# Two-layer transformer trunk mixing dilated, gated linear and retention attention

A Trainium2 kernel in Tile, and a series of changes to it. Each change is traced through the code, then its result is given.

The kernel runs 256 tokens of width 1024 through two layers; each has three attention branches, a gated merge, a residual layer norm and a gated feed-forward block. Weights arrive by DMA in 128 by 1024 units and are split into a high and a low fp32r part, and the large products add three matmuls per term in a PSUM bank. The main program issues the projections, while generators in `side`, stepped by `tick()`, issue the attention work of each branch on the tensor, vector, scalar and GpSimd engines. `Blocks` hands out fixed SBUF and PSUM tiles, with five one-bank `px` blocks for the generators. The clock model behind `settle` chooses when work is issued; dependencies tracked on each tile order the engines.

## The inputs

The reference program's inputs, by name, type and shape:

~~~text
x: float32 [1, 256, 1024]
w_in: float32 [2, 1024, 10768]
w_gla_a2: float32 [2, 16, 256]
b_gla_a: float32 [2, 256]
gla_norm_g: float32 [2, 512]
ret_norm_g: float32 [2, 512]
w_branch: float32 [2, 3, 512, 1024]
b_gate: float32 [2, 3072]
w_out: float32 [2, 1024, 1024]
ln1_g: float32 [2, 1024]
ln1_b: float32 [2, 1024]
w_ffn_gate: float32 [2, 1024, 2816]
w_ffn_up: float32 [2, 1024, 2816]
w_ffn_down: float32 [2, 2816, 1024]
ln2_g: float32 [2, 1024]
ln2_b: float32 [2, 1024]
~~~

## The kernel

This version passes the check below. Parts that the changes do not touch are left out, as marked.

~~~python
import math
from contextlib import ExitStack
import concourse.bass as bass
import concourse.tile as tile
from concourse import mybir
from concourse._compat import with_exitstack
F32 = mybir.dt.float32
F32R = mybir.dt.float32r
U32 = mybir.dt.uint32
AF = mybir.ActivationFunctionType
OP = mybir.AluOpType
AX = mybir.AxisListType
D = 1024
S = 256
L = 2
H = 4
FF = 2816
KT = D // 128
NPAIR = (FF - 512) // 256
ALPHA = (2 * L) ** 0.25
SCALE = 128 ** -0.5
NEG = -3.0e38
DIL = ((128, 1), (512, 4), (2048, 16))
NR = 24
N4 = 7
N2 = 10
STAGE = 6
AHEAD = 12
HOP = 150
OWN = 125
LAG = 2500
MARGIN = 2400
SHORT = 300
WARM = 7
READY = 500
CALM = 500
BACKLOG = 2500
SWITCH = 1500
SWAP = [(i + 16) % 32 for i in range(32)]
UNITS = 60 + 36 + 8 + 8 + 4 + 6 * NPAIR
COLS = {}
# ... lines 42 to 46 left out
NCONST = _n
@with_exitstack
def trunk(ctx: ExitStack, tc: tile.TileContext, wst, xt_in, x_in, cst, tri, pcol, wga, wa2, lnp, out):
    nc = tc.nc
    sb = ctx.enter_context(tc.tile_pool(name="sb", bufs=1))
    dram = ctx.enter_context(tc.tile_pool(name="dram", bufs=1, space=bass.MemoryType.DRAM))
    psp = ctx.enter_context(tc.tile_pool(name="ps", bufs=1, space=bass.MemoryType.PSUM))
    def T(shape, tag, bufs=1, dt=F32):
        return sb.tile(shape, dt, tag=tag, name=tag, bufs=bufs)
    clk = {"P": 0.0, "A": 0.0, "V": 0.0, "G": 0.0, "D": 0.0}
    written, used = {}, {}
    def span(ap):
        pitch = ap.ap[0][0]
        a = ap.offset % pitch
        return ap.tensor.name, a, a + 1 + sum((n - 1) * st for st, n in ap.ap[1:])
    def when(log, ap, e):
        name, a, b = span(ap)
        return max([t + (e != "P" and OWN if by == e else HOP) for x, y, t, by in log.get(name, ()) if x < b and a < y], default=0.0)
    def note(log, ap, t, e):
        name, a, b = span(ap)
        log[name] = [r for r in log.get(name, ()) if r[0] < a or r[1] > b] + [(a, b, t, e)]
    def size(ap):
        n = 1
        for d in ap.shape[1:]:
            n *= d
        return n
    def issue(e, out, ins, ns, after=0):
        t = max([clk[e]] + [when(written, a, e) for a in ins] +
                [when(w, a, None if e == "D" else e) - (OWN if e in "AVG" else 0) + (1000 if e == "D" else 0)
                 for w in (written, used) for a in out])
        clk[e] = t + ns
        for a in out:
            note(written, a, t + ns + after, e if not after else "D")
        for a in ins:
            note(used, a, t + ns, e)
    class Timed:
        def __init__(self, engine, key, rate, fixed):
            self.engine, self.key, self.rate, self.fixed = engine, key, rate, fixed
# ... lines 85 to 100 left out
    V = Timed(nc.vector, "V", 1.04, 65)
    A = Timed(nc.scalar, "A", 0.833, 110)
    G = Timed(nc.gpsimd, "G", 2.1, 450)
    act = A.activation
    stt = V.scalar_tensor_tensor
    ts = V.tensor_scalar
    def mm(out, lhsT, rhs, **k):
        issue("P", [out], [lhsT, rhs], size(out) * (4 if lhsT.dtype == F32 else 1) / 2.4 + 3)
        return nc.tensor.matmul(out, lhsT, rhs, **k)
    def transpose(out, in_):
        issue("P", [out], [in_], size(out) * 2 / 2.4 + 3)
        return nc.tensor.transpose(out, in_, ident)
    def dma(queue, out, in_, rows=128):
        issue("D", [out], [in_], size(out) * rows * 4 / 350, LAG if queue is nc.scalar else 2200)
        return queue.dma_start(out, in_)
    def settle(*aps, margin=MARGIN):
        while any(when(written, a, "P") + margin > clk["P"] for a in aps):
            yield
    class Blocks:
        def __init__(self, pool, n, cols, tag, dt=F32):
            self.free = [pool.tile([128, cols], dt, tag=f"{tag}{i}", name=f"{tag}{i}") for i in range(n)]
        def get(self, n=1):
            while len(self.free) < n:
                yield
            return [self.free.pop(0) for _ in range(n)]
        def main(self, n=1):
            left = 3000
            while len(self.free) < n:
                tick()
                left -= 1
                assert left, "blocks"
            return [self.free.pop(0) for _ in range(n)]
        def put(self, *ts_):
            self.free.extend(ts_)
    R = Blocks(sb, NR, 1024, "r", F32R)
    F4 = Blocks(sb, N4, 1040, "f4")
    F2 = Blocks(sb, N2, 512, "f2")
    PM = Blocks(psp, 3, 512, "pm")
    PS = Blocks(psp, 5, 512, "px")
# ... lines 140 to 142 left out
    def halves(u):
        return (slice(0, 512), slice(512, 1024)) if u == 0 else (slice(0, 1024),)
    def dma_next():
        u = state["dma"]
        if u < total:
            staged[u] = T([128, 1024], "stage", STAGE)
            for c in halves(u):
                if u == 0:
                    start_load(c.start // 512)
                dma(nc.sync, staged[u][:, c], wst[u][:, c])
            state["dma"] += 1
    def can_make():
        return state["made"] - state["freed"] < state["cap"] and len(R.free) >= 2
# ... lines 156 to 173 left out
    def make_lo():
        u = state["whole"]
        src = staged.pop(u)
        hi, lo = parts[u]
        for c in halves(u) if u else ():
            stt(lo[:, c], src[:, c], 1.0, hi[:, c].bitcast(F32), op0=OP.mult, op1=OP.subtract)
        state["whole"] += 1
        if state["dma"] < u + 1 + STAGE:
            dma_next()
    def touch(u):
        state["touched"] = max(state["touched"], u + 1)
        n = 0
        while state["whole"] <= u:
            if state["whole"] < state["made"]:
                make_lo()
            elif len(R.free) >= 2:
                make_hi()
            else:
                tick()
                n += 1
                assert n < 2000, "ring"
        return parts[u]
    def free(u):
        assert u == state["freed"]
        R.put(*parts.pop(u))
        state["freed"] += 1
    side = []
    def spawn(g):
        side.append(g)
    def tick():
        for g in list(side):
            try:
                next(g)
            except StopIteration:
                side.remove(g)
        need = state["touched"] + 2
        late = clk["P"] + (CALM if state["calm"] else BACKLOG)
        if state["whole"] < state["made"]:
            hi = parts[state["whole"]][0]
            if state["whole"] < need or max(clk["V"], when(written, hi, "V")) < late:
                make_lo()
        if state["made"] < min(total, state["touched"] + AHEAD, state["whole"] + 2) and can_make():
            u = state["made"]
            there = u in staged and when(written, staged[u], "A") < clk["P"] + READY
            if u < need or there and min(clk["A"], clk["V"] - SWITCH) < late:
                make_hi()
    done = set()
    OT = {}
    def await_(*keys):
        left = 3000
        while not all(k in done for k in keys):
            tick()
            left -= 1
            assert left, keys
    def until(*keys):
        while not all(k in done for k in keys):
            yield
    XH = T([128, KT, S], "xh", 1, F32R)
    XL = T([128, KT, S], "xl", 1, F32R)
    xts = [F2.main()[0] for _ in range(4)]
    PIECES = ((0, 1), (1, 2), (2, 4), (4, 6), (6, 8))
    def start_piece(i):
        a, b = PIECES[i]
        return a, b, xts[a // 2].rearrange("p (k t) -> p k t", k=2)[:, a % 2:a % 2 + b - a, :]
    def start_load(i):
        a, b, xs = start_piece(i)
        dma(nc.sync, xs, xt_in[:, a:b, :])
    def start_split(i):
        a, b, xs = start_piece(i)
        act(XH[:, a:b, :], xs, AF.Copy)
        stt(XL[:, a:b, :], xs, 1.0, XH[:, a:b, :].bitcast(F32), op0=OP.mult, op1=OP.subtract)
# ... lines 245 to 259 left out
    C = T([128, NCONST], "cst")
    PC = T([128, L, 32], "pcol")
    WA2 = C[32:49, COLS["dilc"][0]:COLS["dils"][1]].rearrange("p (l c) -> p l c", l=L)
    edec = T([128, 8], "edec")
    scr = {g: dram.tile([S, 520], F32, tag=f"scr{g}", name=f"scr{g}") for g in (1, 2)}
    xres = T([128, 2, D], "xres")
    GH = T([128, L, KT * 16], "gah", 1, F32R)
    GL = T([128, L, KT * 16], "gal", 1, F32R)
    hcol = T([128, L, 32], "hcol")
    TRI = T([128, 256], "tri", 1, F32R)
    def start_rest():
# ... lines 271 to 280 left out
        WGA = wg[:, 0:L * KT * 16].rearrange("p (l c) -> p l c", l=L)
# ... lines 282 to 295 left out
    def cs(name):
        a, b = COLS[name]
        return C[:, a:b]
# ... lines 299 to 305 left out
    def ln_params(l, which):
        g, b = F4.main(2)
        nc.scalar.dma_start(g[:, 0:D], lnp[l, 2 * which:2 * which + 1, :].partition_broadcast(128))
        nc.scalar.dma_start(b[:, 0:D], lnp[l, 2 * which + 1:2 * which + 2, :].partition_broadcast(128))
        return g, b
    def xh(k):
        return XH[:, k, :]
    def xl(k):
        return XL[:, k, :]
    def tokens(v, tt, dl):
        return v[:, tt * 128:tt * 128 + 128] if dl == 1 else v.rearrange("p (i c) -> p c i", c=2)[:, tt, :]
    def b_unit(u, i, n, lh, ll, tt, ps, dl=1):
        hi, lo = touch(u)
        for j in range(2):
            k = 2 * i + j
            a, b = tokens(lh(k), tt, dl), tokens(ll(k), tt, dl)
            wh, wl = hi[:, j * 512:j * 512 + 512], lo[:, j * 512:j * 512 + 512]
            mm(ps, a, wh, start=(k == 0), stop=False)
            mm(ps, a, wl, start=False, stop=False)
            mm(ps, b, wh, start=False, stop=(k == 2 * n - 1))
    def b_group(units, lh, ll, tt, ps, dl=1, last=False):
        n = len(units)
        for i, u in enumerate(units):
            b_unit(u, i, n, lh, ll, tt, ps, dl)
            if last:
                free(u)
            if i < n - 1:
                tick()
    def a_pair(units, rh, rl, ps):
        n = len(units)
        for a in range(2):
            for i, u in enumerate(units):
# ... lines 338 to 345 left out
                if a == 1:
                    free(u)
                if not (a == 1 and i == n - 1):
                    tick()
    base = [0]
    def take(n):
        r = list(range(base[0], base[0] + n))
        base[0] += n
        return r
    def ln_first(tt, c, ps, st):
        o = xres[:, tt, c * 512:c * 512 + 512]
        stt(o, o, ALPHA, ps, op0=OP.mult, op1=OP.add)
        V.bn_stats(st[:, c, :], o)
    def ln_rest(tt, st, gb, final):
# ... lines 360 to 378 left out
        for c in range(2):
            yield from settle(xres[:, tt, c * 512:c * 512 + 512], margin=SHORT)
            (pt,) = yield from PS.get()
            for j in range(4):
# ... lines 383 to 396 left out
        def times(x, name):
            x2 = x.rearrange("p (h t) -> p h t", h=2)
            V.tensor_mul(x2, x2, cs(name)[0:32].unsqueeze(1).to_broadcast([32, 2, S]))
# ... lines 400 to 403 left out
    def dil_group(l, g, dblk, m, den, outs):
# ... lines 405 to 409 left out
        if whole:
            P = (yield from F2.get()) + (yield from F4.get())
            O = P[1]
        else:
            P = yield from F2.get(2)
            (O,) = yield from F4.get()
            O2 = O.rearrange("p (t c) -> p t c", t=2)
            st = O2[:, :, 512:520]
        yield from settle(qb, kb)
        for tt in range(2):
            nb = tt + 1 if whole else 1
            n = 128 * nb
            b = yield from PS.get(nb)
            per = H // nb
            nm = T([128, H], "nm", 2)
            mt = m[tt][:, 0, :] if whole else st[:, tt, 0:H]
            dt = den[tt][:, 0, :] if whole else st[:, tt, H:2 * H]
            for h in range(H):
                o = b[h // per][:, (h % per) * n:(h % per) * n + n]
                if whole:
                    mm(o, qT[:, h, tt * 128:tt * 128 + 128], kT[:, h, 0:n], start=True, stop=True)
                else:
                    mm(o, tokens(qT[:, h, :], tt, 2), tokens(kT[:, h, :], tt, 2), start=True, stop=True)
            for h in range(H):
                o = b[h // per][:, (h % per) * n:(h % per) * n + n]
                V.tensor_tensor_reduce(
                    out=P[tt][:, h * n:h * n + n], in0=o, in1=mk[:, tt * 128:tt * 128 + n] if whole else mk,
                    op0=OP.add, op1=OP.max, scale=1.0, scalar=NEG, accum_out=mt[:, h:h + 1])
            PS.put(*b)
# ... lines 439 to 443 left out
        F4.put(qb, kb)
        for tt in (1, 0) if whole else (0, 1):
            nb = tt + 1 if whole else 1
            pts = []
            for i in range(nb):
                yield from settle(P[tt])
                (pt,) = yield from PS.get()
                for j in range(4):
# ... lines 452 to 454 left out
                if (tt + i) % 2:
                    act(s, pt, AF.Copy)
                else:
                    V.tensor_copy(s, pt)
                PS.put(pt)
                pts.append(s)
            if not (whole and tt):
                F2.put(P[tt])
            yield from until((l, "vd", g, tt))
            vd = dblk[g, 2]
            yield from settle(vd, *pts)
            (po,) = yield from PS.get()
            for h in range(H):
                for kt in range(nb):
                    c = h * nb + kt
                    v0 = (kt if whole else tt) * 512 + h * 128
                    mm(po[:, h * 128:h * 128 + 128], pts[c // 4][:, (c % 4) * 128:(c % 4) * 128 + 128],
                       vd[:, v0:v0 + 128], start=(kt == 0), stop=(kt == nb - 1))
            F2.put(*pts)
            if whole:
                act(O[:, tt * 512:tt * 512 + 512], po, AF.Copy)
            else:
                act(O2[:, tt, 0:512], po, AF.Copy)
            PS.put(po)
# ... lines 479 to 482 left out
        if not whole:
            yield from settle(scr[g])
            dma(nc.scalar, O2, scr[g].rearrange("(t p) d -> p t d", p=128))
        outs[g] = O
        done.add((l, "dil", g))
        if g == 2:
            yield from settle(outs[1], outs[2])
            for tt in range(2):
                dil_combine(tt, m, den, outs)
                yield
            yield from settle(outs[0])
            F4.put(outs[1], outs[2])
            yield from head_out(l, "oc", outs[0], None)
# ... lines 496 to 523 left out
    def gla_gates(l, E):
        (pg,) = yield from PS.get()
        for k in range(KT):
            o = pg[0:16, 0:S]
            gh, gl = GH[:, l, k * 16:k * 16 + 16], GL[:, l, k * 16:k * 16 + 16]
            mm(o, gh, xh(k), start=(k == 0), stop=False)
            mm(o, gh, xl(k), start=False, stop=False)
            mm(o, gl, xh(k), start=False, stop=(k == KT - 1))
        V.tensor_copy(gaT[0:16, :], pg[0:16, 0:S])
        PS.put(pg)
        yield from settle(gaT)
        la, sp, *es = yield from F2.get(5)
        for n, b in zip(("pos", "neg", "suf"), es):
            E[n] = b
        (pz,) = yield from PS.get()
        for tt in range(2):
            mm(pz[:, tt * 256:tt * 256 + 256], gaT[:, tt * 128:tt * 128 + 128], WA2[:, l, :], start=True, stop=True)
        nc.scalar.preload_act_table_set("natural_log_exp_and_others")
        clk["A"] += 1300
# ... lines 543 to 549 left out
        stt(lr[:, 512:1024], la, 1.0, lr[:, 0:512].bitcast(F32), op0=OP.mult, op1=OP.subtract)
        yield from settle(lr)
        for tt in range(2):
            (pb,) = yield from PS.get()
            c = slice(tt * 256, tt * 256 + 256)
            for i in range(2):
                for j in range(2):
                    r = lr[:, j * 512 + tt * 256:j * 512 + tt * 256 + 256]
                    mm(pb[:, i * 256:i * 256 + 256], TRI[:, i * 128:i * 128 + 128], r, start=(j == 0), stop=(j == 1))
            act(E["pos"][:, c], pb[:, 0:256], AF.Exp)
            act(E["neg"][:, c], pb[:, 0:256], AF.Exp, scale=-1.0)
# ... lines 561 to 564 left out
        for tt in range(2):
            for pr in range(2):
                mm(pd[:, pr * 4 + tt * 2:pr * 4 + tt * 2 + 2], la[:, tt * 256 + pr * 128:tt * 256 + pr * 128 + 128],
                   cs("chm"), start=True, stop=True)
        act(edec, pd[:, 0:8], AF.Exp)
        PS.put(pd)
# ... lines 571 to 573 left out
    def gla_all(l, E, pss, vb, sg):
        yield from until((l, "gates"))
        (qkb,) = yield from F4.get()
        (kdb,) = yield from F2.get()
        qk = qkb[:, 0:1024].rearrange("p (j t) -> p j t", j=4)
        attz = []
        for tt in range(2):
            yield from until((l, "gqk", tt))
            ps = pss.pop(tt)
            qs, az = yield from F2.get(2)
            attz.append(az)
            G.memset(az, 0.0)
            c = slice(tt * 256, tt * 256 + 256)
            stt(qs[:, 0:256], ps[:, 0:256], 0.125, E["pos"][:, c], op0=OP.mult, op1=OP.mult)
            V.tensor_mul(qs[:, 256:512], ps[:, 256:512], E["neg"][:, c])
            V.tensor_mul(kdb[:, c], ps[:, 256:512], E["suf"][:, c])
            PM.put(ps)
            yield from settle(qs)
            (pt,) = yield from PS.get()
            for j in range(4):
                transpose(pt[:, j * 128:j * 128 + 128], qs[:, j * 128:j * 128 + 128])
            act(qk[:, :, tt * 128:tt * 128 + 128], pt.rearrange("p (j t) -> p j t", j=4), AF.Copy)
            PS.put(pt)
            F2.put(qs)
            yield from settle(qkb)
            pa = yield from PS.get(2)
            for h in range(H):
                r0 = (h % 2) * 64
                c = (h // 2) * 128
                mm(pa[h % 2][:, c:c + 128], qk[r0:r0 + 64, 2 + h // 2, tt * 128:tt * 128 + 128],
                   qk[r0:r0 + 64, h // 2, tt * 128:tt * 128 + 128], start=True, stop=True)
            for e in range(2):
                V.copy_predicated(az[:, e * 256:e * 256 + 256].rearrange("p (h t) -> p h t", h=2),
                                          cs("cmask").bitcast(U32).unsqueeze(1).to_broadcast([128, 2, 128]),
                                          pa[e][:, 0:256].rearrange("p (h t) -> p h t", h=2))
            PS.put(*pa)
        F2.put(*[E[n] for n in ("pos", "neg", "suf")])
        yield from until((l, "gv", 0), (l, "gv", 1))
        val = vb[0][:, 0:1024].rearrange("p (t c) -> p t c", t=2)
        sblk = yield from F2.get(2)
        Ss = {n: sblk[n // 2][:, (n % 2) * 256:(n % 2) * 256 + 256].rearrange("p (r c) -> p r c", r=2)
              for n in range(1, 4)}
        for n in range(3):
            tt, r0 = n // 2, (n % 2) * 64
            yield from settle(kdb, vb[0])
            (pk,) = yield from PS.get()
            for pr in range(2):
                mm(pk[:, pr * 256:pr * 256 + 256],
                   kdb[r0:r0 + 64, tt * 256 + pr * 128:tt * 256 + pr * 128 + 128],
                   val[r0:r0 + 64, tt, pr * 256:pr * 256 + 256], start=True, stop=True)
            s = Ss[n + 1]
            for e in range(2):
                q0 = e * 64
                both = pk.rearrange("p (r c) -> p r c", r=2)[q0:q0 + 64, :, e * 128:e * 128 + 128]
                if n == 0:
                    act(s[q0:q0 + 64], both, AF.Copy)
                for pr in range(2):
                    src = pk[q0:q0 + 64, pr * 256 + e * 128:pr * 256 + e * 128 + 128]
                    if n:
                        stt(s[q0:q0 + 64, pr, :], Ss[n][q0:q0 + 64, pr, :],
                            edec[q0:q0 + 64, pr * 4 + n:pr * 4 + n + 1], src, op0=OP.mult, op1=OP.add)
            PS.put(pk)
            yield
        F2.put(kdb)
        yield from settle(*sblk)
        for tt in range(2):
            po = yield from PS.get(2)
            oh = [po[h % 2][:, (h // 2) * 128:(h // 2) * 128 + 128] for h in range(H)]
            for h in range(H):
                o = oh[h]
                a0 = ((h % 2) * 2 + h // 2) * 128
                mm(o, attz[tt][:, a0:a0 + 128], val[:, tt, h * 128:h * 128 + 128], start=True, stop=True,
                   skip_group_check=True)
                for c in range(2):
                    n = 2 * tt + c
                    if n == 0:
                        continue
                    r0 = (h % 2) * 64
                    mm(o[c * 64:c * 64 + 64, :], qk[r0:r0 + 64, h // 2, n * 64:n * 64 + 64],
                       Ss[n][r0:r0 + 64, h // 2, :], start=False, stop=True, skip_group_check=True)
            ss = T([128, H], "gss", 2)
            jk = T([128, 128], "junk")
            for h in range(H):
                act(jk, oh[h], AF.Square, accum_out=ss[:, h:h + 1])
            ts(ss, ss, 1.0 / 128, 1e-6, op0=OP.mult, op1=OP.add)
            rs = T([128, H], "grs", 2)
            G.tensor_tensor(rs, ss, half, op=OP.pow)
            for h in range(H):
                g = sg[:, tt * 512 + h * 128:tt * 512 + h * 128 + 128]
                stt(g, oh[h], rs[:, h:h + 1], g, op0=OP.mult, op1=OP.mult)
            PS.put(*po)
            F2.put(attz[tt])
            yield
        F4.put(qkb, vb[0])
        F2.put(*sblk)
        yield from settle(sg)
        yield from head_out(l, "oa", sg, 24)
    def ret_all(l, pss, vb, sg):
        yield from until((l, "rqk", 0))
        (qkb,) = yield from F4.get()
        (db,) = yield from F2.get()
        qk = qkb[:, 0:1024].rearrange("p (j t) -> p j t", j=4)
        kd = db[:, 0:256]
        qd = db[:, 256:512].rearrange("p (j t) -> p j t", j=2)
        ats = []
        for tt in range(2):
            yield from until((l, "rqk", tt))
            ps = pss.pop(tt)
            p8 = ps.rearrange("p (h d) -> p h d", h=8)
            b1, b2 = yield from F2.get(2)
            rot = b1.rearrange("p (h d) -> p h d", h=8)
            t2 = b2.rearrange("p (h d) -> p h d", h=8)
            ct = cs("retc")[:, tt * 64:tt * 64 + 64].unsqueeze(1)
            sn = cs("rets")[:, tt * 64:tt * 64 + 64].unsqueeze(1)
            V.tensor_mul(rot, p8, ct.to_broadcast([128, 8, 64]))
            V.tensor_mul(t2[:, :, 0:32], p8[:, :, 32:64], sn[:, :, 0:32].to_broadcast([128, 8, 32]))
# ... lines 690 to 692 left out
            if tt == 0:
                V.tensor_mul(kd.rearrange("p (h d) -> p h d", h=H), rot[:, 4:8, :],
                                     cs("kdec").unsqueeze(2).to_broadcast([128, H, 64]))
            else:
                V.tensor_mul(t2[:, 0:4, :], rot[:, 0:4, :],
                                     cs("qdec").unsqueeze(2).to_broadcast([128, H, 64]))
            yield from settle(b1, b2)
            (pt,) = yield from PS.get()
            for j in range(4):
                transpose(pt[:, j * 128:j * 128 + 128], b1[:, j * 128:j * 128 + 128])
            act(qk[:, :, tt * 128:tt * 128 + 128], pt.rearrange("p (j t) -> p j t", j=4), AF.Copy)
            if tt == 1:
                (pt2,) = yield from PS.get()
                for j in range(2):
                    transpose(pt2[:, j * 128:j * 128 + 128], b2[:, j * 128:j * 128 + 128])
                act(qd, pt2[:, 0:256].rearrange("p (j t) -> p j t", j=2), AF.Copy)
                PS.put(pt2)
            PS.put(pt)
            F2.put(b1, b2)
            yield from settle(qkb)
            pa = yield from PS.get(2)
            for h in range(H):
                r0 = (h % 2) * 64
                c = (h // 2) * 128
                mm(pa[h % 2][:, c:c + 128], qk[r0:r0 + 64, 2 + h // 2, tt * 128:tt * 128 + 128],
                   qk[r0:r0 + 64, h // 2, tt * 128:tt * 128 + 128], start=True, stop=True)
            (at,) = yield from F2.get()
            for e in range(2):
                c = slice(e * 256, e * 256 + 256)
                V.tensor_mul(at[:, c], pa[e][:, 0:256], cs("dmat")[:, c])
            PS.put(*pa)
            ats.append(at)
        F4.put(qkb)
        yield from until((l, "rv", 0), (l, "rv", 1))
        val = vb[0][:, 0:1024].rearrange("p (t c) -> p t c", t=2)
        yield from settle(db, vb[0])
        (pk,) = yield from PS.get()
        for pr in range(2):
            mm(pk[:, pr * 256:pr * 256 + 256], kd[:, pr * 128:pr * 128 + 128], val[:, 0, pr * 256:pr * 256 + 256],
               start=True, stop=True)
        (sblk,) = yield from F2.get()
        s = sblk[:, 0:256].rearrange("p (r c) -> p r c", r=2)
        for e in range(2):
            q0 = e * 64
            act(s[q0:q0 + 64, :, :], pk.rearrange("p (r c) -> p r c", r=2)[q0:q0 + 64, :, e * 128:e * 128 + 128], AF.Copy)
        PS.put(pk)
        for tt in range(2):
            yield from settle(sblk, ats[tt], vb[0])
            po = yield from PS.get(2)
            oh = [po[h % 2][:, (h // 2) * 128:(h // 2) * 128 + 128] for h in range(H)]
            for h in range(H):
                o = oh[h]
                a0 = ((h % 2) * 2 + h // 2) * 128
                r0 = (h % 2) * 64
                mm(o, ats[tt][:, a0:a0 + 128], val[:, tt, h * 128:h * 128 + 128], start=True, stop=(tt == 0))
                if tt:
                    mm(o, qd[r0:r0 + 64, h // 2, :], s[r0:r0 + 64, h // 2, :], start=False, stop=True)
            st = T([128, H, 6], "rst", 2)
            mv = T([128, H, 2], "rmv", 2)
            for h in range(H):
                V.bn_stats(st[:, h, :], oh[h])
            for h in range(H):
                V.bn_aggr(mv[:, h, :], st[:, h, :])
            ve = T([128, H], "rve", 2)
            ts(ve, mv[:, :, 1], 1e-5, None, op0=OP.add)
            rs = T([128, H], "rrs", 2)
            G.tensor_tensor(rs, ve, half, op=OP.pow)
            on = ats[tt]
            for h in range(H):
                ts(on[:, h * 128:h * 128 + 128], oh[h], mv[:, h, 0:1], rs[:, h:h + 1],
                   op0=OP.subtract, op1=OP.mult)
            PS.put(*po)
            g = sg[:, tt * 512:tt * 512 + 512]
            V.tensor_mul(g, g, on)
            F2.put(on)
            yield
        F4.put(vb[0])
        F2.put(db, sblk)
        yield from settle(sg)
        yield from head_out(l, "ob", sg, 28)
    def head_out(l, key, o, col):
        OH, OL = OT[l, key] = yield from R.get(2)
        for hp in range(2):
            (pt,) = yield from PS.get()
            for e in range(2):
                for tt in range(2):
                    c = tt * 512 + (2 * hp + e) * 128
                    transpose(pt[:, e * 256 + tt * 128:e * 256 + tt * 128 + 128], o[:, c:c + 128])
            if col is None:
                oh = OH[:, hp * 512:hp * 512 + 512]
                act(oh, pt, AF.Copy)
                stt(OL[:, hp * 512:hp * 512 + 512], pt, 1.0, oh.bitcast(F32), op0=OP.mult, op1=OP.subtract)
            else:
                for e in range(2):
                    h = 2 * hp + e
                    oh = OH[:, h * 256:h * 256 + 256]
                    g = hcol[:, l, col + h:col + h + 1]
                    act(oh, pt[:, e * 256:e * 256 + 256], AF.Copy, scale=g)
                    stt(OL[:, h * 256:h * 256 + 256], pt[:, e * 256:e * 256 + 256], g, oh.bitcast(F32),
                        op0=OP.mult, op1=OP.subtract)
            PS.put(pt)
# ... lines 794 to 796 left out
    for l in range(L):
# ... lines 798 to 801 left out
        dblk = {}
        def chunk(dl=1, frees=True):
            us = take(4)
            for tt in range(2):
                ps = PM.main()[0]
                b_group(us, xh, xl, tt, ps, dl, tt == 1 and frees)
                yield tt, ps
                tick()
        def value(g, tt, ps):
            if (g, 2) not in dblk:
                dblk[g, 2] = F4.main()[0]
            act(dblk[g, 2][:, tt * 512:tt * 512 + 512], ps, AF.Copy)
            PM.put(ps)
            done.add((l, "vd", g, tt))
        sgs = {}
        def gate(b, tt, ps, pool=PM):
            if b not in sgs:
                sgs[b] = F4.main()[0]
            o = sgs[b][:, tt * 512:tt * 512 + 512]
            act(o, ps, AF.Tanh, scale=0.5)
            stt(o, o, 1.0, ps, op0=OP.add, op1=OP.mult)
            pool.put(ps)
        us = take(8)
        if l == 0:
            pss = [PM.main(2), PS.main(2)]
            for i in range(4):
                for w in range(2):
                    for tt in range(2):
                        b_unit(us[2 * i + w], i, 4, xh, xl, tt, pss[w][tt])
                        tick()
                    free(us[2 * i + w])
            F2.put(*xts)
            spawn(start_rest())
            for tt in range(2):
                value(0, tt, pss[0][tt])
                gate(0, tt, pss[1][tt], PS)
        else:
            for tt in range(2):
                pss = PM.main(2)
                for i in range(4):
                    for w in range(2):
                        b_unit(us[2 * i + w], i, 4, xh, xl, tt, pss[w])
                        if tt:
                            free(us[2 * i + w])
                        if i < 3 or w == 0:
                            tick()
# ... lines 848 to 850 left out
        for g in range(3):
# ... lines 852 to 854 left out
            for which in range(2):
                for hp in range(2):
                    us = take(2)
                    ps = PM.main()[0]
                    a_pair(us, xh, xl, ps)
                    if hp == 0:
                        dblk[g, which] = F4.main()[0]
                    spawn(dil_rot(ps, dblk[g, which][:, hp * 512:hp * 512 + 512]))
                    if which and hp:
                        spawn(dil_group(l, g, dblk, m, den, douts))
                    tick()
        state["cap"] = (NR - 6) // 2
        E = {}
# ... lines 868 to 870 left out
        for pre, fn in (("g", lambda a, b: gla_all(l, E, a, b, sgs[0])),
                        ("r", lambda a, b: ret_all(l, a, b, sgs[1]))):
            pss = {}
            vb = []
            for tt, ps in chunk():
                pss[tt] = ps
                done.add((l, pre + "qk", tt))
                if tt == 0:
                    spawn(fn(pss, vb))
            for tt, ps in chunk():
                if not vb:
                    vb.append(F4.main()[0])
                act(vb[0][:, tt * 512:tt * 512 + 512], ps, AF.Copy)
                PM.put(ps)
                done.add((l, pre + "v", tt))
        state["cap"] = (NR - 10) // 2
        MM = []
        for d in range(4):
            tg = []
            for br in range(3):
                us = take(2)
                ps = PM.main()[0]
                a_pair(us, xh, xl, ps)
                t = F2.main()[0]
                for a in range(2):
# ... lines 896 to 902 left out
            for br, key in ((2, "oc"), (0, "oa"), (1, "ob")):
                await_((l, key))
                OH, OL = OT[l, key]
                us = take(1)
                ps = PM.main()[0]
                a_pair(us, lambda k: OH[:, k * 256:k * 256 + 256], lambda k: OL[:, k * 256:k * 256 + 256], ps)
                if br == 2:
                    stt(mg, tg[br], 1.0, ps, op0=OP.add, op1=OP.mult)
                else:
                    stt(tg[br], tg[br], 1.0, ps, op0=OP.add, op1=OP.mult)
                    V.tensor_add(mg, mg, tg[br])
# ... lines 914 to 918 left out
            if d % 2 == 0:
                MM.append(R.main(2))
            c = slice((d % 2) * 512, (d % 2) * 512 + 512)
            mh = MM[-1][0][:, c]
            act(mh, mg, AF.Copy, scale=0.5)
# ... lines 924 to 926 left out
        ln1 = ln_params(l, 0)
        us = take(8)
        for tt in range(2):
            st = T([128, 2, 6], "lnst", 2)
            for c in range(2):
                ps = PM.main()[0]
                state["calm"] = c == 1
                b_group(us[4 * c:4 * c + 4], lambda k: MM[k // 4][0][:, (k % 4) * 256:(k % 4) * 256 + 256],
                        lambda k: MM[k // 4][1][:, (k % 4) * 256:(k % 4) * 256 + 256], tt, ps, last=tt == 1)
                ln_first(tt, c, ps, st)
                PM.put(ps)
                if c == 1:
                    spawn(ln_rest(tt, st, ln1, False))
                tick()
                state["calm"] = False
        R.put(*MM[0], *MM[1])
        state["cap"] = (NR - 5) // 2
        def split(ht):
            v = ht.rearrange("p (s a t) -> p s a t", s=2, a=2)
            return v[:, 0], v[:, 1]
        def h_split(hh, hl, src):
            act(hh, src, AF.Copy, scale=0.5)
            stt(hl, src, 0.5, hh.bitcast(F32), op0=OP.mult, op1=OP.subtract)
        def ffn_b(tt, pg, pu, ht):
            t, hb = yield from F2.get(2)
            act(t, pg, AF.Tanh, scale=0.5)
            stt(t, t, 1.0, pg, op0=OP.add, op1=OP.mult)
            V.tensor_mul(hb, t, pu)
            PM.put(pg, pu)
            yield from settle(hb)
            (pt,) = yield from PS.get()
            for j in range(4):
                transpose(pt[:, j * 128:j * 128 + 128], hb[:, j * 128:j * 128 + 128])
            for j in range(2):
                hh, hl = split(ht[j])
                h_split(hh[:, :, tt * 128:tt * 128 + 128], hl[:, :, tt * 128:tt * 128 + 128],
                        pt[:, j * 256:j * 256 + 256].rearrange("p (a t) -> p a t", a=2))
            PS.put(pt)
            F2.put(t, hb)
            done.add((l, "hb", tt))
        ug, uu = take(4), take(4)
        hb = R.main(2)
        for tt in range(2):
            pg, pu = PM.main(2)
            b_group(ug, xh, xl, tt, pg, last=tt == 1)
            tick()
            b_group(uu, xh, xl, tt, pu, last=tt == 1)
            spawn(ffn_b(tt, pg, pu, hb))
            tick()
        ln2 = ln_params(l, 1)
        acc = {}
        def down(u, ht, j, tt, first, last, cc=(0, 1)):
            hi, lo = touch(u)
            hh, hl = split(ht)
            a, b = hh[:, j, tt * 128:tt * 128 + 128], hl[:, j, tt * 128:tt * 128 + 128]
            for c in cc:
                o = acc[tt, c]
                wh, wl = hi[:, c * 512:c * 512 + 512], lo[:, c * 512:c * 512 + 512]
                mm(o, a, wh, start=first, stop=False)
                mm(o, a, wl, start=False, stop=False)
                mm(o, b, wh, start=False, stop=last)
        def down_pair(ht, first):
            us = take(2)
            for j in range(2):
                for tt in range(2):
                    down(us[j], ht, j, tt, first and j == 0, False)
                    tick()
                free(us[j])
            R.put(ht)
        pend = []
        for p in range(NPAIR):
            ug, uu = take(2), take(2)
            pg = PM.main()[0]
            a_pair(ug, xh, xl, pg)
            t = F2.main()[0]
            act(t, pg, AF.Tanh, scale=0.5)
            stt(t, t, 1.0, pg, op0=OP.add, op1=OP.mult)
            PM.put(pg)
            tick()
            pu = PM.main()[0]
            a_pair(uu, xh, xl, pu)
            ht = R.main()[0]
            V.tensor_mul(t, t, pu)
            PM.put(pu)
            h_split(ht[:, 0:512], ht[:, 512:1024], t)
            F2.put(t)
            pend.append(ht)
            tick()
            if p == 0:
                await_((l, "hb", 0), (l, "hb", 1))
                banks = PS.main(4)
                for tt in range(2):
                    for c in range(2):
                        acc[tt, c] = banks[tt * 2 + c]
                down_pair(hb[0], True)
                down_pair(hb[1], False)
            elif p < NPAIR - 2:
                down_pair(pend.pop(0), False)
        last_us = take(2 * len(pend))
        final = l == L - 1
        for tt in range(2):
            st = T([128, 2, 6], "lnst", 2)
            for cc in ((0,), (1,)) if tt else ((0, 1),):
                for i, u in enumerate(last_us):
                    state["calm"] = i > 2 and 1 in cc
                    down(u, pend[i // 2], i % 2, tt, False, i == len(last_us) - 1, cc)
                    if cc == (1,):
                        free(u)
                    if 1 not in cc or i < len(last_us) - 1:
                        tick()
                for c in cc:
                    ln_first(tt, c, acc[tt, c], st)
            PS.put(acc[tt, 0], acc[tt, 1])
            spawn(ln_rest(tt, st, ln2, final))
            tick()
            state["calm"] = False
        R.put(*pend)
    while side:
        tick()
def _constants(np):
# ... lines 1047 to 1050 left out
    def put(name, a):
        c[:, COLS[name][0]:COLS[name][1]] = a.reshape(128, -1)
# ... lines 1053 to 1060 left out
    def rope(n, base):
        inv = np.float32(base) ** (-np.arange(n // 2, dtype=np.float32) * np.float32(2.0) / np.float32(n))
        ang = (np.arange(S, dtype=np.float32)[:, None] * inv.astype(np.float32)[None, :]).astype(np.float64)
        co, si = np.cos(ang), np.sin(ang)
        a = np.concatenate([co, co], 1).reshape(2, 128, n).transpose(1, 0, 2)
        b = np.concatenate([-si, si], 1).reshape(2, 128, n).transpose(1, 0, 2)
        return a, b
# ... lines 1068 to 1071 left out
    put("dilc", np.tile(a.transpose(2, 1, 0).reshape(32, S), (4, 1)))
    put("dils", np.tile(b.transpose(2, 1, 0).reshape(32, S), (4, 1)))
# ... lines 1074 to 1079 left out
def _sums(np):
    i = np.arange(128)
    r, q = i[:, None], i[None, :]
    same = (r // 64) == (q // 64)
    return np.concatenate([np.where(same & (r <= q), 1 / 16, 0.0), np.where(same & (r > q), 1 / 16, 0.0)], 1).astype(np.float32)
# ... lines 1085 to 1087 left out
    def by_rows(m):
        nonlocal n
        k = m.shape[0] // 256
        w[n:n + k] = m.reshape(k, 2, 128, 512).transpose(0, 2, 1, 3).reshape(k, 128, 1024)
        n += k
    def by_cols(m):
        nonlocal n
        k = m.shape[0] // 512
        w[n:n + k] = m.reshape(k, 4, 128, 256).transpose(0, 2, 1, 3).reshape(k, 128, 1024)
        n += k
    def plain(m):
        nonlocal n
        k = m.shape[0] // 128
        w[n:n + k] = m.reshape(k, 128, 1024)
        n += k
# ... lines 1103 to 1123 left out
        def pair(p):
            by_cols(w_gate[l][:, 512 + p * 256:768 + p * 256])
            by_cols(w_up[l][:, 512 + p * 256:768 + p * 256])
        def rows(p):
            plain(w_down[l][512 + p * 256:768 + p * 256])
# ... lines 1129 to 1141 left out
def kernel(x, w_in, w_gla_a2, b_gla_a, gla_norm_g, ret_norm_g, w_branch, b_gate, w_out,
# ... lines 1143 to 1151 left out
    def columns(v, n):
        return v.reshape(L, n, 128).transpose(2, 0, 1)
# ... lines 1154 to 1165 left out
    }
    nc = bacc.Bacc("TRN2", target_bir_lowering=False, num_devices=1)
    args = [nc.dram_tensor(f"in_{k}_dram", v.shape, F32, kind="ExternalInput").ap() for k, v in arrays.items()]
    out = nc.dram_tensor("out_0_dram", (S, D), F32, kind="ExternalOutput").ap()
# ... lines 1170 to 1175 left out
~~~

## The check

Each version is built for the chip and then run in the instruction-level simulator with its race detector on. The run must end, and the outputs must be finite and agree with the reference within bounds. A version can fail by a data race (a PSUM bank conflict among them), a semaphore race, a deadlock, NaN or inf, wrong values, a read of memory that it has not written, or a refusal by the build. The simulator fills memory that was never written with NaN and refuses most reads of bytes that still belong to an earlier tile. Tile gives a tile its slot at its first write; tiles of one tag take their slots in the order in which the code first writes them, while other ready work may be reordered; a deadlock over slots is found when the kernel is built.

## Change 1, to the kernel above

~~~diff
--- before.py
+++ after.py
@@ -613,14 +613,17 @@
         sblk = yield from F2.get(2)
         Ss = {n: sblk[n // 2][:, (n % 2) * 256:(n % 2) * 256 + 256].rearrange("p (r c) -> p r c", r=2)
               for n in range(1, 4)}
+        yield from settle(kdb, vb[0])
+        pks = yield from PS.get(3)
+        for tt in range(2):
+            for pr in range(2):
+                for n in (0, 1) if tt == 0 else (2,):
+                    r0 = (n % 2) * 64
+                    mm(pks[n][:, pr * 256:pr * 256 + 256],
+                       kdb[r0:r0 + 64, tt * 256 + pr * 128:tt * 256 + pr * 128 + 128],
+                       val[r0:r0 + 64, tt, pr * 256:pr * 256 + 256], start=True, stop=True)
         for n in range(3):
-            tt, r0 = n // 2, (n % 2) * 64
-            yield from settle(kdb, vb[0])
-            (pk,) = yield from PS.get()
-            for pr in range(2):
-                mm(pk[:, pr * 256:pr * 256 + 256],
-                   kdb[r0:r0 + 64, tt * 256 + pr * 128:tt * 256 + pr * 128 + 128],
-                   val[r0:r0 + 64, tt, pr * 256:pr * 256 + 256], start=True, stop=True)
+            pk = pks[n]
             s = Ss[n + 1]
             for e in range(2):
                 q0 = e * 64
@@ -640,17 +643,16 @@
             po = yield from PS.get(2)
             oh = [po[h % 2][:, (h // 2) * 128:(h // 2) * 128 + 128] for h in range(H)]
             for h in range(H):
-                o = oh[h]
                 a0 = ((h % 2) * 2 + h // 2) * 128
-                mm(o, attz[tt][:, a0:a0 + 128], val[:, tt, h * 128:h * 128 + 128], start=True, stop=True,
+                mm(oh[h], attz[tt][:, a0:a0 + 128], val[:, tt, h * 128:h * 128 + 128], start=True, stop=True,
                    skip_group_check=True)
+            for r in range(2):
                 for c in range(2):
                     n = 2 * tt + c
-                    if n == 0:
-                        continue
-                    r0 = (h % 2) * 64
-                    mm(o[c * 64:c * 64 + 64, :], qk[r0:r0 + 64, h // 2, n * 64:n * 64 + 64],
-                       Ss[n][r0:r0 + 64, h // 2, :], start=False, stop=True, skip_group_check=True)
+                    for e in range(2) if n else ():
+                        r0 = e * 64
+                        mm(oh[2 * r + e][c * 64:c * 64 + 64, :], qk[r0:r0 + 64, r, n * 64:n * 64 + 64],
+                           Ss[n][r0:r0 + 64, r, :], start=False, stop=True, skip_group_check=True)
             ss = T([128, H], "gss", 2)
             jk = T([128, 128], "junk")
             for h in range(H):
@@ -741,12 +743,13 @@
             po = yield from PS.get(2)
             oh = [po[h % 2][:, (h // 2) * 128:(h // 2) * 128 + 128] for h in range(H)]
             for h in range(H):
-                o = oh[h]
                 a0 = ((h % 2) * 2 + h // 2) * 128
+                mm(oh[h], ats[tt][:, a0:a0 + 128], val[:, tt, h * 128:h * 128 + 128], start=True, stop=True,
+                   skip_group_check=True)
+            for h in range(H) if tt else ():
                 r0 = (h % 2) * 64
-                mm(o, ats[tt][:, a0:a0 + 128], val[:, tt, h * 128:h * 128 + 128], start=True, stop=(tt == 0))
-                if tt:
-                    mm(o, qd[r0:r0 + 64, h // 2, :], s[r0:r0 + 64, h // 2, :], start=False, stop=True)
+                mm(oh[h], qd[r0:r0 + 64, h // 2, :], s[r0:r0 + 64, h // 2, :], start=False, stop=True,
+                   skip_group_check=True)
             st = T([128, H, 6], "rst", 2)
             mv = T([128, H, 2], "rmv", 2)
             for h in range(H):
~~~

The change issues the three state products of `gla_all` into three banks taken together, and in `gla_all` and `ret_all` issues all four heads' `start=True` products before the `start=False` ones. Two things are to be checked: whether `PS.get(3)` can always be served from the five `px` blocks, and whether the written-bits of `oh[0]` and `oh[1]` are still set when their `start=False` matmuls arrive.

`PS` owns five `px` blocks, and `get` removes none until all three are free, so `gla_all` waits for `pks` with no `px` block in hand. Once it has them, six `mm` calls and the reads follow. Each trip ends in `PS.put(pk)` and a bare `yield`, which waits for no block. In the printed lines `ret_all` holds at most two across a yield, which leaves three once the generators spawned earlier have put theirs back. This place holds.

`oh[0]` and `oh[2]` are columns 0 to 127 and 128 to 255 of `po[0]`; `oh[1]` and `oh[3]` lie likewise in `po[1]`. Each block is one 2 KiB bank. The Trainium skill, "PSUM — Partial Sum Buffer", states that a starting matmul clears the written-bits of the whole bank over the quadrants it writes, leaving the data.

All four `attz[tt]` products start. Head 2 therefore clears the bits under `oh[0]`, and head 3 those under `oh[1]`. The `Ss[n]` products with `start=False` then overwrite there instead of adding: tokens 64 to 255 of heads 0 and 1 lose their `attz` term. `ret_all`, spawned later, loses its `ats[1]` term in those heads the same way. Both reach the output.

Verdict: it gives wrong values.

Result: the version gave wrong values.

~~~text
output 0 (1, 256, 1024): relative error 8.393e-01 (under 2e-2 is asked for); farthest at (0, 251, 361): -2.636141777038574 for 2.568784713745117
~~~

## Change 2, to the kernel above

This one passes the check and is taken as given; some later changes start from it.

~~~diff
--- before.py
+++ after.py
@@ -613,14 +613,17 @@
         sblk = yield from F2.get(2)
         Ss = {n: sblk[n // 2][:, (n % 2) * 256:(n % 2) * 256 + 256].rearrange("p (r c) -> p r c", r=2)
               for n in range(1, 4)}
+        yield from settle(kdb, vb[0])
+        pks = yield from PS.get(3)
+        for tt in range(2):
+            for pr in range(2):
+                for n in (0, 1) if tt == 0 else (2,):
+                    r0 = (n % 2) * 64
+                    mm(pks[n][:, pr * 256:pr * 256 + 256],
+                       kdb[r0:r0 + 64, tt * 256 + pr * 128:tt * 256 + pr * 128 + 128],
+                       val[r0:r0 + 64, tt, pr * 256:pr * 256 + 256], start=True, stop=True)
         for n in range(3):
-            tt, r0 = n // 2, (n % 2) * 64
-            yield from settle(kdb, vb[0])
-            (pk,) = yield from PS.get()
-            for pr in range(2):
-                mm(pk[:, pr * 256:pr * 256 + 256],
-                   kdb[r0:r0 + 64, tt * 256 + pr * 128:tt * 256 + pr * 128 + 128],
-                   val[r0:r0 + 64, tt, pr * 256:pr * 256 + 256], start=True, stop=True)
+            pk = pks[n]
             s = Ss[n + 1]
             for e in range(2):
                 q0 = e * 64
~~~

## Change 3, on top of change 2

~~~diff
--- before.py
+++ after.py
@@ -643,17 +643,16 @@
             po = yield from PS.get(2)
             oh = [po[h % 2][:, (h // 2) * 128:(h // 2) * 128 + 128] for h in range(H)]
             for h in range(H):
-                o = oh[h]
                 a0 = ((h % 2) * 2 + h // 2) * 128
-                mm(o, attz[tt][:, a0:a0 + 128], val[:, tt, h * 128:h * 128 + 128], start=True, stop=True,
+                mm(oh[h], attz[tt][:, a0:a0 + 128], val[:, tt, h * 128:h * 128 + 128], start=(h < 2), stop=True,
                    skip_group_check=True)
+            for r in range(2):
                 for c in range(2):
                     n = 2 * tt + c
-                    if n == 0:
-                        continue
-                    r0 = (h % 2) * 64
-                    mm(o[c * 64:c * 64 + 64, :], qk[r0:r0 + 64, h // 2, n * 64:n * 64 + 64],
-                       Ss[n][r0:r0 + 64, h // 2, :], start=False, stop=True, skip_group_check=True)
+                    for e in range(2) if n else ():
+                        r0 = e * 64
+                        mm(oh[2 * r + e][c * 64:c * 64 + 64, :], qk[r0:r0 + 64, r, n * 64:n * 64 + 64],
+                           Ss[n][r0:r0 + 64, r, :], start=False, stop=True, skip_group_check=True)
             ss = T([128, H], "gss", 2)
             jk = T([128, 128], "junk")
             for h in range(H):
@@ -744,12 +743,13 @@
             po = yield from PS.get(2)
             oh = [po[h % 2][:, (h // 2) * 128:(h // 2) * 128 + 128] for h in range(H)]
             for h in range(H):
-                o = oh[h]
                 a0 = ((h % 2) * 2 + h // 2) * 128
+                mm(oh[h], ats[tt][:, a0:a0 + 128], val[:, tt, h * 128:h * 128 + 128], start=True, stop=True,
+                   skip_group_check=True)
+            for h in range(H) if tt else ():
                 r0 = (h % 2) * 64
-                mm(o, ats[tt][:, a0:a0 + 128], val[:, tt, h * 128:h * 128 + 128], start=True, stop=(tt == 0))
-                if tt:
-                    mm(o, qd[r0:r0 + 64, h // 2, :], s[r0:r0 + 64, h // 2, :], start=False, stop=True)
+                mm(oh[h], qd[r0:r0 + 64, h // 2, :], s[r0:r0 + 64, h // 2, :], start=False, stop=True,
+                   skip_group_check=True)
             st = T([128, H, 6], "rst", 2)
             mv = T([128, H, 2], "rmv", 2)
             for h in range(H):
~~~

The change groups the output matmuls of `gla_all` and `ret_all` so that all heads' first products precede the accumulating ones, with `start=(h < 2)` in `gla_all` and `start=True` in `ret_all`. Two things are to be checked: whether the `attz[tt]` products of heads 2 and 3 overwrite old bank contents, and whether each `qd` product adds to its head's `ats[tt]` product.

In `gla_all`, head 0's `attz[tt]` product starts in `po[0]`: it clears the written-bits of all 512 columns on 128 partitions and sets those of columns 0 to 127. Head 2's product, with `start=False`, falls on columns 128 to 255, still clear, and overwrites them. Heads 1 and 3 do the same in `po[1]`. No later start disturbs these bits, so each `Ss[n]` product adds. This place holds.

In `ret_all` the layout of `oh` is the same, but all four `ats[tt]` products carry `start=True`. Head 0 sets the bits of columns 0 to 127 of `po[0]`; head 2 then clears the whole bank's bits and sets only columns 128 to 255. Head 3 does that to head 1 in `po[1]`. The data survives, so `tt` 0, which has no `qd` products, is right.

At `tt` 1 the `qd` products of heads 0 and 1 arrive with `start=False` on clear bits and overwrite; those of heads 2 and 3 add. Heads 0 and 1 lose their `ats[1]` term for tokens 128 to 255. `ts` normalises the remainder with `mv` and `rs`, and it flows through `sg` to the output.

Verdict: it gives wrong values.

Result: the version gave wrong values.

~~~text
output 0 (1, 256, 1024): relative error 5.551e-01 (under 2e-2 is asked for); farthest at (0, 232, 406): 3.0445024967193604 for -1.1306160688400269
~~~

## Change 4, to the kernel above

~~~diff
--- before.py
+++ after.py
@@ -640,17 +640,16 @@
             po = yield from PS.get(2)
             oh = [po[h % 2][:, (h // 2) * 128:(h // 2) * 128 + 128] for h in range(H)]
             for h in range(H):
-                o = oh[h]
                 a0 = ((h % 2) * 2 + h // 2) * 128
-                mm(o, attz[tt][:, a0:a0 + 128], val[:, tt, h * 128:h * 128 + 128], start=True, stop=True,
+                mm(oh[h], attz[tt][:, a0:a0 + 128], val[:, tt, h * 128:h * 128 + 128], start=(h < 2), stop=True,
                    skip_group_check=True)
+            for r in range(2):
                 for c in range(2):
                     n = 2 * tt + c
-                    if n == 0:
-                        continue
-                    r0 = (h % 2) * 64
-                    mm(o[c * 64:c * 64 + 64, :], qk[r0:r0 + 64, h // 2, n * 64:n * 64 + 64],
-                       Ss[n][r0:r0 + 64, h // 2, :], start=False, stop=True, skip_group_check=True)
+                    for e in range(2) if n else ():
+                        r0 = e * 64
+                        mm(oh[2 * r + e][c * 64:c * 64 + 64, :], qk[r0:r0 + 64, r, n * 64:n * 64 + 64],
+                           Ss[n][r0:r0 + 64, r, :], start=False, stop=True, skip_group_check=True)
             ss = T([128, H], "gss", 2)
             jk = T([128, 128], "junk")
             for h in range(H):
~~~

The change issues the four `attz[tt]` products of `gla_all` first, with `start` set only for the first two heads, and then the `Ss[n]` products ordered by `r`, `c` and `e`. Two things are to be checked: whether the `start=False` products of heads 2 and 3 find clear written-bits in `po`, and whether each 64-partition `Ss[n]` product adds to the right head's `attz[tt]` product.

Heads 0 and 2 share `po[0]`, at columns 0 to 127 and 128 to 255; heads 1 and 3 share `po[1]`. The product of head 0 starts, spans 128 partitions, and so clears the written-bits of its whole bank before setting its own 128 columns, as the Trainium skill's page "PSUM — Partial Sum Buffer" describes. Head 2's `start=False` product then meets clear bits, overwrites old contents, and sets the bits. Head 1 prepares `po[1]` for head 3. All four ranges end with bits set on every quadrant.

The second loops address `oh[2 * r + e]` with `r0 = e * 64`, row index `r` and chunk `n = 2 * tt + c`. Putting `h = 2 * r + e` gives `h // 2 = r` and `(h % 2) * 64 = r0`, so `qk` and `Ss[n]` are the slices that belong to head `h`.

`c` picks partitions 0 to 63 or 64 to 127. At `tt` 0 only `n` 1 runs, four products; at `tt` 1, `n` 2 and 3 give eight. Each `(h, n)` occurs once and adds on set bits. Heads at rows 0 write `po[0]`, heads at rows 64 write `po[1]`, so the two row tiles use separate banks.

Verdict: it passes the check.

Result: the version passed the check.

## Change 5, on top of change 2

~~~diff
--- before.py
+++ after.py
@@ -643,17 +643,16 @@
             po = yield from PS.get(2)
             oh = [po[h % 2][:, (h // 2) * 128:(h // 2) * 128 + 128] for h in range(H)]
             for h in range(H):
-                o = oh[h]
                 a0 = ((h % 2) * 2 + h // 2) * 128
-                mm(o, attz[tt][:, a0:a0 + 128], val[:, tt, h * 128:h * 128 + 128], start=True, stop=True,
+                mm(oh[h], attz[tt][:, a0:a0 + 128], val[:, tt, h * 128:h * 128 + 128], start=(h < 2), stop=True,
                    skip_group_check=True)
+            for r in range(2):
                 for c in range(2):
                     n = 2 * tt + c
-                    if n == 0:
-                        continue
-                    r0 = (h % 2) * 64
-                    mm(o[c * 64:c * 64 + 64, :], qk[r0:r0 + 64, h // 2, n * 64:n * 64 + 64],
-                       Ss[n][r0:r0 + 64, h // 2, :], start=False, stop=True, skip_group_check=True)
+                    for e in range(2) if n else ():
+                        r0 = e * 64
+                        mm(oh[2 * r + e][c * 64:c * 64 + 64, :], qk[r0:r0 + 64, r, n * 64:n * 64 + 64],
+                           Ss[n][r0:r0 + 64, r, :], start=False, stop=True, skip_group_check=True)
             ss = T([128, H], "gss", 2)
             jk = T([128, 128], "junk")
             for h in range(H):
@@ -744,12 +743,13 @@
             po = yield from PS.get(2)
             oh = [po[h % 2][:, (h // 2) * 128:(h // 2) * 128 + 128] for h in range(H)]
             for h in range(H):
-                o = oh[h]
                 a0 = ((h % 2) * 2 + h // 2) * 128
+                mm(oh[h], ats[tt][:, a0:a0 + 128], val[:, tt, h * 128:h * 128 + 128], start=(h < 2), stop=True,
+                   skip_group_check=True)
+            for h in range(H) if tt else ():
                 r0 = (h % 2) * 64
-                mm(o, ats[tt][:, a0:a0 + 128], val[:, tt, h * 128:h * 128 + 128], start=True, stop=(tt == 0))
-                if tt:
-                    mm(o, qd[r0:r0 + 64, h // 2, :], s[r0:r0 + 64, h // 2, :], start=False, stop=True)
+                mm(oh[h], qd[r0:r0 + 64, h // 2, :], s[r0:r0 + 64, h // 2, :], start=False, stop=True,
+                   skip_group_check=True)
             st = T([128, H, 6], "rst", 2)
             mv = T([128, H, 2], "rmv", 2)
             for h in range(H):
@@ -978,21 +978,22 @@
             tick()
         ln2 = ln_params(l, 1)
         acc = {}
-        def down(u, ht, j, tt, first, last, cc=(0, 1)):
+        def down(u, ht, j, tt, first, last, cc=(0, 1), narrow=False):
             hi, lo = touch(u)
             hh, hl = split(ht)
             a, b = hh[:, j, tt * 128:tt * 128 + 128], hl[:, j, tt * 128:tt * 128 + 128]
             for c in cc:
                 o = acc[tt, c]
                 wh, wl = hi[:, c * 512:c * 512 + 512], lo[:, c * 512:c * 512 + 512]
-                mm(o, a, wh, start=first, stop=False)
-                mm(o, a, wl, start=False, stop=False)
-                mm(o, b, wh, start=False, stop=last)
+                for q in (slice(0, 256), slice(256, 512)) if narrow and c == 1 else (slice(0, 512),):
+                    mm(o[:, q], a, wh[:, q], start=first, stop=False)
+                    mm(o[:, q], a, wl[:, q], start=False, stop=False)
+                    mm(o[:, q], b, wh[:, q], start=False, stop=last)
         def down_pair(ht, first):
             us = take(2)
             for j in range(2):
                 for tt in range(2):
-                    down(us[j], ht, j, tt, first and j == 0, False)
+                    down(us[j], ht, j, tt, first and j == 0, False, narrow=j == 1 and tt == 1)
                     tick()
                 free(us[j])
             R.put(ht)
~~~

The change groups the output matmuls of `gla_all` and `ret_all` with `start=(h < 2)`, and splits some `down` matmuls on `acc[1, 1]` into two 256-column halves. Two things are to be checked: whether heads 2 and 3 overwrite and every later product accumulates in `po`, and whether the `narrow` halves add each term once to every column of `acc[1, 1]` without clearing the other half's written-bits.

In both generators `oh[h]` lies in `po[h % 2]`, at column `(h // 2) * 128`. Heads 0 and 1 start: each clears its bank's written-bits over 128 partitions and sets columns 0 to 127. Heads 2 and 3 come with `start=False` on columns 128 to 255, whose bits are clear, so they overwrite and set them. No later matmul on `po` starts. The `Ss[n]` products, with `2 * r + e` as head, and the `qd` products at `tt` 1 all meet set bits and add.

`down_pair` passes `first and j == 0` beside `narrow=j == 1 and tt == 1`, so every narrow call has `first` false and clears nothing. The bits of `acc[1, 1]` were set on all 512 columns by the full-width starting product at `j` 0 of `down_pair(hb[0], True)`.

In a narrow call `c` 1 runs `q` over columns 0 to 255 and 256 to 511. Each half receives `a` with `wh`, `a` with `wl` and `b` with `wh`, sliced by the same `q`: six matmuls, each column adding each term once. Calls from the tail leave `narrow` false and keep `slice(0, 512)`.

Verdict: it passes the check.

Result: the version passed the check.
